# A change to a kernel

A Trainium2 kernel in raw Bass. Each change is traced through the code before it is run; then its result is given, and at the end why.

## The inputs

From the reference program:

~~~python
D_MODEL = 1024
BATCH = 1
SEQ = 512
DEPTH = 1
CHUNK = 64
HEAD_DIM = 64
N_HEADS_FOX = 8
N_HEADS_CHUNK = 8
WIDTH_FOX = N_HEADS_FOX * HEAD_DIM
WIDTH_CHUNK = N_HEADS_CHUNK * HEAD_DIM
LEFT_CHUNKS = 8
BAND_CHUNKS = LEFT_CHUNKS + 1
REL_CLIP = 128
Q_BLOCK = 128
D_FF = 2816
CONV_WIDTH = 3
LN_EPS = 1e-5
N_MOD = 6
PROJ_SIZES = (WIDTH_FOX, WIDTH_FOX, WIDTH_FOX, N_HEADS_FOX,
              WIDTH_CHUNK, WIDTH_CHUNK, WIDTH_CHUNK, D_MODEL, D_MODEL)
PROJ_COLS = sum(PROJ_SIZES)
DEPTH_2 = 2
N_MIXERS = 2
N_META = 16
N_HEADS = 16
QK_NOPE_DIM = 64
QK_ROPE_DIM = 32
QK_HEAD_DIM = QK_NOPE_DIM + QK_ROPE_DIM
V_HEAD_DIM = 64
Q_LORA_RANK = 384
KV_LORA_RANK = 256
ROPE_THETA = 10000.0
POOL_WINDOWS = (2, 4, 8, 16)
N_POOL_GROUPS = len(POOL_WINDOWS)
POOL_GROUP_DIM = D_MODEL // N_POOL_GROUPS
NORM_EPS = 1e-6
N_MLA_LAYERS = len(range(0, DEPTH_2, N_MIXERS))
N_POOL_LAYERS = DEPTH_2 - N_MLA_LAYERS
_drawn_inputs = setup_inputs
def setup_inputs(seed=0):
    out = dict(first_inputs(seed))
    for name, value in second_inputs(seed + 1).items():
        if name != "x":
            out[name + "_2"] = value
    return out
def setup_inputs(seed=0):
    import zlib
    import numpy as np
    out = dict(_drawn_inputs(seed))
    spreads = {}
    factors = {'rel_bias': 2.98, 'conv_b': 5.038, 'b_ada': 2.886, 'ffn_conv_b_2': 5.217}
    for name, (base, spread) in spreads.items():
        noise = np.random.default_rng([zlib.crc32(name.encode()), seed]).standard_normal(out[name].shape)
        drawn = base * np.exp(spread * noise) if base else spread * noise
        out[name] = __import__('jax').numpy.asarray(drawn.astype(out[name].dtype))
    for name, factor in factors.items():
        out[name] = (out[name] * factor).astype(out[name].dtype)
    return out
~~~

## The kernel

This version passes the check below. Parts that the changes do not touch are left out, as marked.

~~~python
from contextlib import ExitStack
import concourse.bass as bass
from concourse import mybir
P = 128
D = 1024
KD = D // P
S1 = 512
META = 16
S2 = S1 + META
H1 = 8
H2 = 16
FF = 2816
# ... lines 13 to 19 left out
BLK = 1024
C_PAD = P - META
SHIFT = 16
RING = 4
# ... lines 24 to 30 left out
STAGES = [
# ... lines 32 to 37 left out
BLK0, _n = {}, 0
for _name, _b, _t in STAGES:
    BLK0[_name] = _n
# ... lines 41 to 52 left out
NB = {name: b for name, b, _ in STAGES}
FULL0, FREE0, _f, _u = {}, {}, 0, [0, 0, 0, 0]
TAILS = {"wo": (1, 4), "down_b": (1, 4), "pool": (0, 8), "down_c": (1, 4)}
# ... lines 56 to 59 left out
TAIL_N = {name: j for j, name in enumerate(TAILS)}
TAIL0 = {name: sum(n for _, n in list(TAILS.values())[:j]) for name, j in TAIL_N.items()}
def tiles_in(name, k, before=None):
    return sum(1 for n, _, p in BATCH[name][:before] for j in range(n) if (p + j) % 4 == k)
# ... lines 64 to 86 left out
COL2 = 512 - HALF2
HALVES = ((0, HALF2), (HALF2, S2))
FIRST = {"up_c": META - 2, "down_c": META}
# ... lines 90 to 92 left out
for _name, _w in [("c", 8), ("b_ada", 48), ("ln1_g", 8), ("ln1_b", 8), ("ln2_g", 8), ("ln2_b", 8),
                  ("b_f", 1), ("qk_scale", 4), ("rel_far", 8), ("sel", 8),
                  ("mix_pre", 16), ("mix_post", 16), ("ffn_pre", 16), ("ffn_post", 16),
                  ("q_norm", 3), ("kv_norm", 2), ("pool_scale", 8), ("eps", 2),
                  ("cnt", 64), ("conv", 3 * 4 * 2 * KF)]:
    VEC[_name] = _v
    _v += _w
NVEC = _v
SET_UP = 14
# ... lines 102 to 107 stand in the diff
            return ctx.enter_context(nc.sbuf_tensor(name, [P, cols], dt))
        def region(*tensors):
            with ExitStack() as over:
                return [over.enter_context(nc.sbuf_tensor(n, [P, c], dt)) for n, c, dt in tensors]
        def sem(name):
            return ctx.enter_context(nc.semaphore(name))
        X = sb("X", KD * S2)
        w_raw = sb("w_raw", RING * BLK)
        w_hi = sb("w_hi", RING * BLK, F32R)
        w_lo = sb("w_lo", RING * BLK, F32R)
        work = sb("work", 4 * S2)
        RS = sb("RS", S2)
# ... lines 120 to 123 left out
        ones = sb("ones", P)
# ... lines 125 to 134 left out
        (m_out,) = region(("m_out", KD * S2, F32))
# ... lines 136 to 166 left out
        PS = ctx.enter_context(nc.psum_tensor("PS", [P, 4, 2 * 512], F32))
        w_in = [sem(f"w_in{i}") for i in range(RING)]
        w_hi_ok, w_lo_ok = sem("w_hi_ok"), sem("w_lo_ok")
        w_used = sem("w_used")
        full = sem("full")
        free = [sem(f"free{i}") for i in range(4)]
# ... lines 173 to 185 left out
        sq4_ok, sum4_ok = sem("sq4_ok"), sem("sum4_ok")
# ... lines 187 to 205 left out
        pieces_ok = sem("pieces_ok")
# ... lines 207 to 212 left out
        tail_ok, sqm_ok, sum_ok = halves("tail_ok"), halves("sqm_ok"), halves("sum_ok")
        mo_a = sem("mo_a")
        ln2_ok, r02_ok, rs2_ok = halves("ln2_ok"), halves("r02_ok"), halves("rs2_ok")
        wm_ok, xh_ok, sqx_ok = halves("wm_ok"), halves("xh_ok"), halves("sqx_ok")
# ... lines 217 to 227 left out
        def half(s, name=None):
            return max(HALVES[s][0], FIRST.get(name, 0)), HALVES[s][1]
        def hf(t, k, s, name=None):
            a, b = half(s, name)
            return t[:, k * S2 + a:k * S2 + b]
        def psum_half(k, s, name=None):
            a, b = half(s, name)
            return PS[:, k, COL2 + a:COL2 + b]
# ... lines 236 to 312 left out
        def v1(name, i):
            c = VEC[name]
            if isinstance(i, int):
                return vec[:, c + i:c + i + 1]
            return vec[:, ds(i + c, 1)]
        def wtile(t, slot, kk, m, cols=4):
            o = slot * BLK + (kk * cols + m) * P
            return t[:, o:o + P]
# ... lines 321 to 346 left out
        def wait_half_out(eng, name, s, i):
            if s == 0:
                eng.wait_ge(mo_a, TAIL0[name] + i + 1)
            else:
                bi, g = (i // 4, 0) if name == "pool" else (0, 1)
                wait_out(eng, name, bi, i % 4, g)
# ... lines 353 to 413 left out
        TURNED = (slice(64, P), slice(0, 64))
# ... lines 415 to 455 left out
        def _(sp):
            for k in range(KD):
                sp.dma_start(X[:, k * S2 + META:(k + 1) * S2], xT[k]).then_inc(x_in[k], 16)
            def load_w(n, slot, at=None):
                if at is None:
                    at = n if n > BLK0["forget"] else (n + 1) % (BLK0["forget"] + 1)
                sp.wait_ge(w_lo_ok, n + 1)
                sp.dma_start(w_raw[:, slot * BLK:(slot + 1) * BLK],
                             stream[ds(at, 1)].rearrange("a p c -> p (a c)")).then_inc(w_in[slot], 16)
            def load_ada(n, slot):
                if isinstance(n, int) and n < KD:
                    pass
                elif isinstance(n, int) and n < 3 * KD:
                    c, k = divmod(n - KD, KD)
                    if k in ADA_PE:
                        sp.wait_ge(ada_pe, c * len(ADA_PE) + ADA_PE.index(k) + 1)
                    else:
                        sp.wait_ge(ada_used, c * ADA_DVE + k + 1)
                else:
                    sp.wait_ge(ada_used, n + (2 * ADA_DVE - 3 * KD + 1))
# ... lines 476 to 489 left out
            with sp.Fori(0, 2) as g:
# ... lines 491 to 500 left out
            n0 = BLK0["merge"] + RING
            for n in range(24, n0):
                load_w(n, n % 4)
            n1 = n0 + -n0 % 4
            for n in range(n0, n1):
                load_w(n, n % 4)
            with sp.Fori(0, (NBLK - n1) // 4) as g:
                for j in range(4):
                    load_w(g * 4 + (n1 + j), j, g * 4 + (n1 + j))
            for n in range(NBLK - NBLK % 4, NBLK):
# ... lines 511 to 518 stand in the diff
        def _(pe):
            cnt_ = {"sq": 0, "norm": 0}
            pe.sem_inc(w_used, RING)
            pe.sem_inc(pt_full, 2)
            def spans(T, name=None):
                return [(0, S1, 0)] if T == S1 else [(*half(s, name), COL2) for s in range(2)]
            def mm3(out, w_h, w_l, x_h, x_l, cuts, start, stop):
                last = None
                for i, (w, x) in enumerate(((w_l, x_h), (w_h, x_l), (w_h, x_h))):
                    for a, b, c0 in cuts:
                        last = pe.matmul(out[:, c0 + a:c0 + b], w, x[:, a:b], start=start and i == 0,
                                         stop=stop and i == 2)
                return last
            def begin(name, batch, i, g):
                pe.wait_ge(free[(BATCH[name][batch][2] + i) % 4], free_before(name, batch, i, g) + 1)
            def batch(name, bi, g, n, blocks, tiles, kks, cols, x, T, h_ready=None, between=None, place=None):
                done = 0
                for bi_, b in enumerate(blocks):
# ... lines 537 to 539 left out
                    for m in range(tiles):
# ... lines 541 to 544 left out
                        for k in range(kk):
# ... lines 546 to 548 left out
                            xh, xl = x(kt)
# ... lines 550 to 554 left out
                    last.then_inc(w_used, 1)
# ... lines 556 to 580 left out
            def attention1():
                def scores(n):
# ... lines 583 to 592 left out
                    for j, (l, r) in enumerate(((q_lo, kh), (q_hi, kl), (q_hi, kh))):
                        for par in range(2):
                            rows = slice(64 * par, 64 * par + 64)
# ... lines 596 to 639 left out
                for n in range(STEPS1):
                    p, i = divmod(n, NQ1)
                    if n + 1 < STEPS1:
                        if n == 0:
                            pe.wait_ge(free[1], FREE0["merge"][1] + 1)
                        scores(n + 1)
                    if n == 0:
                        pe.wait_ge(free[2], FREE0["merge"][2] + 1)
                    else:
                        if n == 1:
                            pe.wait_ge(free[3], FREE0["merge"][3] + 1)
# ... lines 651 to 657 left out
            def attention2():
# ... lines 659 to 680 left out
                def turn_over(p, t):
# ... lines 682 to 685 left out
                    for j in range(i + 1):
                        k0, kn = KEYS2[j]
# ... lines 688 to 760 left out
            with pe.Fori(0, 2) as g:
                for b in range(4):
# ... lines 763 to 776 left out
                    last.then_inc(w_used, 1)
            pe.wait_ge(free[0], FREE0["merge"][0] + 1)
# ... lines 779 to 800 left out
            def half_block(name, b, s, rows, k0, x, start, stop, begin_tile=None, told=0, teller=None, h_wait=None,
# ... lines 802 to 806 left out
                for m in range(4):
                    if begin_tile is not None:
                        begin_tile(m)
                    for k in range(rows):
                        if m == 0 and h_wait is not None:
                            h_wait(k0 + k)
                        xh, xl = x(k0 + k)
# ... lines 814 to 843 left out
            def spread(name, s, i):
                l = NORMS1[name]
                pe.wait_ge(dg1_ok, 2 * value1(l, s, i))
                pe.matmul(spread1(i, s), ones[:, :], diag1(i, s), start=True, stop=True).then_inc(row1_ok, 1)
# ... lines 848 to 855 left out
            def tail1(name, x, rows, ready):
                nb = NB[name]
                n0 = BLK0[name] + nb
                done = 0
                for b in range(nb - 4):
                    slot = (n0 + b) % RING
                    w_ready(n0 + b)
                    for m in range(4):
                        if b == 0:
                            begin(name, 0, m, 1)
                        for k in range(rows[b]):
                            if m == 0:
                                ready(done + k)
                            xh, xl = x(done + k)
                            last = mm3(PS[:, m, :], wtile(w_hi, slot, k, m), wtile(w_lo, slot, k, m), xh, xl,
                                       CUTS1, b == 0 and k == 0, False)
                    last.then_inc(w_used, 1)
                    done += rows[b]
                r0 = done
# ... lines 875 to 885 left out
                for s in range(2):
                    done = r0
                    for i in range(4):
# ... lines 889 to 893 left out
                        if s:
                            last.then_inc(w_used, 1)
# ... lines 896 to 899 left out
            def head1(name, before, x, cuts=None):
# ... lines 901 to 908 left out
                for s in range(2):
# ... lines 910 to 915 left out
                    for b in range(4):
# ... lines 917 to 920 left out
                        if s:
                            last.then_inc(w_used, 1)
                    if s == 0:
                        spread_last(before, 1)
            def bank_free(name, slot, s):
                wait_half_out(pe, name, s, TAILS[name][1] - 4 + slot)
            def sum_squares(name, s):
                j, n = TAIL_N[name], TAILS[name][1]
                bank_free(name, 0, s)
                if n == 4:
                    pe.wait_ge(sum4_ok, (1, 2, None, 3)[j])
                    pe.matmul(psum_half(0, s, name), ones[:, :], hf(RS, 0, s, name), start=True, stop=False)
                for m in range(n):
                    pe.wait_ge(sqm_ok[s], TAIL0[name] + m + 1)
# ... lines 935 to 940 stand in the diff
                        bank_free(name, 1, s)
                    pe.wait_ge(sqx_ok[s], TAIL_N[name] * KD + k + 1)
                    last = pe.matmul(psum_half(1, s), ones[:, :], hf(sqx, k, s), start=k == 0, stop=k == KD - 1)
                if k == KD - 1:
                    last.then_inc(sum_ok[s], 1)
            def tail(name, x, rows):
                nb = NB[name]
                n0 = BLK0[name] + nb
                r0 = sum(rows[:nb - 4])
                if nb > 4:
                    done = 0
                    for b in range(nb - 4):
                        slot = (n0 + b) % RING
                        w_ready(n0 + b)
                        for m in range(4):
                            if b == 0:
                                begin(name, 0, m, 1)
                            for k in range(rows[b]):
                                xh, xl = x(done + k)
                                last = mm3(PS[:, m, :], wtile(w_hi, slot, k, m), wtile(w_lo, slot, k, m), xh, xl,
                                           spans(S2, name), b == 0 and k == 0, False)
                        last.then_inc(w_used, 1)
# ... lines 963 to 969 stand in the diff
                                          told=(4 - s) * final, teller=tail_ok[s],
                                          aside=(lambda m: sum_squares(name, 0) if m == 2 else None)
                                          if s and b == nb - 4 else None)
# ... lines 973 to 978 stand in the diff
                        if s == 0:
                            bank_free(before, m, 0)
                        else:
                            begin(name, 0, m, 0)
                    def h_wait(k):
                        pe.wait_ge(hh_ok[s], h_base + k + 1)
# ... lines 985 to 989 left out
                    if s:
                        last.then_inc(w_used, 1)
            def pool_rows(i, k):
# ... lines 993 to 995 left out
                last = pe.matmul(PS[0:tn, z, o:o + 256], X[:, k * S2 + t0:k * S2 + t0 + tn], w_raw[:, w:w + 256],
                                 start=k % 2 == 0, stop=k % 2 == 1)
                if i == 4 and k % 4 == 3:
                    last.then_inc(w_used, 1)
                elif i < 4 and k == KD - 1:
                    last.then_inc(zt_ok, 1)
            def pool_norm(s, k):
                pe.wait_ge(sqx_ok[s], TAIL_N["down_b"] * KD + k + 1)
# ... lines 1004 to 1007 left out
                if k == KD - 1:
                    last.then_inc(sum_ok[s], 1)
            def pool_tiles(s):
                for k in range(KD):
                    if s == 0 and k % 4 == 0:
                        pe.wait_ge(w_hi_ok, BLK0["pool"] + k // 4 + 1)
                    pe.wait_ge(xh_ok[s], TAIL_N["down_b"] * KD + k + 1)
# ... lines 1015 to 1033 left out
            def pool_square(s, m):
                pe.wait_ge(sqm_ok[s], TAIL0["pool"] + m + 1)
                last = pe.matmul(psum_half(0, s), ones[:, :], hf(sqx, m, s), start=m == 0, stop=m == 7)
                if m == 7:
                    last.then_inc(sum_ok[s], 1)
            def pool_half(s):
# ... lines 1040 to 1042 left out
                for m in range(8):
                    if s == 0 and m >= 2:
                        pe.wait_ge(mo_a, TAIL0["pool"] + m - 2 + 1)
                    elif s and m == 2:
                        pe.wait_ge(mo_a, TAIL0["pool"] + 8)
# ... lines 1048 to 1063 left out
                    last.then_inc(tail_ok[s], 1)
# ... lines 1065 to 1094 left out
            for g in range(2):
                for b in range(4):
# ... lines 1097 to 1101 left out
                    for j in range(2):
# ... lines 1103 to 1106 left out
                        for k in range(3):
                            pe.wait_ge(h_ok, KD + k + 1)
                            xh, xl = cx(0)(k)
                            last = mm3(PS[:, m, :], wtile(w_hi, slot, k, j, 2), wtile(w_lo, slot, k, j, 2),
                                       xh, xl, spans(S2), k == 0, k == 2)
                        last.then_inc(full if j == 0 else w_used, 1)
            pe.wait_ge(h_ok, KD + 5)
            for b in range(2):
                slot = (BLK0["uk"] + b) % RING
                pe.wait_ge(w_lo_ok, BLK0["uk"] + b + 1 + RING)
                for m in range(4):
                    begin("uk", b, m, 0)
                    for k in range(2):
                        xh, xl = cx(3)(k)
# ... lines 1121 to 1124 left out
                last.then_inc(w_used, 1)
            for b in range(2):
# ... lines 1127 to 1139 left out
                last.then_inc(w_used, 1)
            for k in range(4):
                pe.wait_ge(free[k], FREE0["wo"][k] + 1)
# ... lines 1143 to 1156 left out
            sum_squares("wo", 1)
            head("up_b", "wo", 0, 0)
            head("up_b", "wo", 1, 0)
            ffn2("up_b", "down_b", KF)
            pool_tiles(0)
            pool_tiles(1)
            pool_half(0)
            pool_half(1)
# ... lines 1165 to 1171 stand in the diff
            gp.sem_inc(fin_ok, 2)
            def lower(n, slot):
                gp.wait_ge(w_hi_ok, n + 1)
                o = slice(slot * BLK, (slot + 1) * BLK)
                gp.tensor_tensor(w_lo[:, o], w_raw[:, o], w_hi[:, o].bitcast(F32), ALU.subtract)\
                  .then_inc(w_lo_ok, 1)
            def lower_pieces(name, a=0, b=RING, told=True):
                for n in range(BLK0[name] + a, BLK0[name] + b):
                    gp.wait_ge(w_hi_ok, n + 1)
                    for j in range(4):
                        o = slice(n % RING * BLK + j * 256, n % RING * BLK + (j + 1) * 256)
                        ins = gp.tensor_tensor(w_lo[:, o], w_raw[:, o], w_hi[:, o].bitcast(F32), ALU.subtract)
                    if told:
                        ins.then_inc(w_lo_ok, 1)
                if not told:
                    ins.then_inc(pieces_ok, 1)
# ... lines 1188 to 1305 left out
            def add_x(name, s):
                j = TAIL_N[name]
                for k in range(KD):
                    gp.wait_ge(wm_ok[s], j * KD + k + 1)
                    x = hf(X, k, s, name)
                    gp.tensor_tensor(x, x, hf(work, k % 2, s, name), ALU.add).then_inc(xh_ok[s], 1)
            lower_blocks(BLK0["wo"] + RING, BLK0["up_b"])
            lower_ahead("up_b")
            add_x("wo", 1)
            lower_blocks(BLK0["up_b"] + RING, BLK0["pool"])
            lower_pieces("up_c", 0, 2, False)
            gp.wait_ge(pieces_ok, 1)
            gp.wait_ge(w_used, BLK0["pool"] + 2 + RING)
            gp.sem_inc(w_lo_ok, 4)
# ... lines 1320 to 1325 stand in the diff
            chain = Chain(act_, act)
            act_.sem_inc(p_ok, 2)
            def log_and_exp():
                act_.preload_act_table_set("natural_log_exp_and_others")
            def copy(out, in_, scale=1.0):
                return act_.activation(out, in_, ACT.Copy, scale=scale)
            def upper(name, b, g=0):
                n = BLK0[name] + b
                slot = n % RING
                per = NB[name]
                act_.wait_ge(w_in[slot], g * (16 * per // RING) + 16 * (n // RING + 1))
                act_.wait_ge(w_used, g * per + (n + 1))
                if isinstance(g, int) and BLK0["uq"] <= n + g * per < BLK0["uk"]:
                    for i, ((out, _), (_, raw)) in enumerate(zip(doubled(w_hi, n, slot), doubled(w_raw, n, slot))):
                        ins = copy(out, raw)
                        if i == 3:
                            ins.then_inc(w_hi_ok, 1)
                else:
                    o = slice(slot * BLK, (slot + 1) * BLK)
                    copy(w_hi[:, o], w_raw[:, o]).then_inc(w_hi_ok, 1)
# ... lines 1346 to 1376 left out
            def deviation(n, T, eps, bank=0, t=None):
                ln, r0 = t if t is not None else (ht(work, 2, T), ht(work, 3, T))
                act_.wait_ge(n_sq_used, cnt_["sq"])
                cnt_["ln"] += 1
                act_.activation(ln, psumT(bank, T), ACT.Ln, bias=v1("eps", eps), scale=1.0 / (n * P)).then_inc(n_ln, 1)
                act_.wait_ge(n_ln, cnt_["ln"])
                act_.activation(r0, ln, ACT.Exp, scale=-0.5).then_inc(n_r0, 1)
            def take_first(name):
# ... lines 1385 to 1387 left out
                def take(_):
                    for m in range(4):
                        wait_tile(act_, name, 0, m)
                        tile = full_row(m_out, m, name)
                        copy(tile, PS[:, m, COL2 + FIRST.get(name, 0):COL2 + S2]).then_inc(out_sem(name, 0, m), 1)
# ... lines 1393 to 1397 left out
            def upper_ahead(before, name, i):
# ... lines 1399 to 1401 left out
                act_.wait_ge(w_used, BLK0[before] + 1 + RING)
                o = slice(slot * BLK, (slot + 1) * BLK)
                copy(own_room[name][0][:, o], w_raw[:, o]).then_inc(w_hi_ok, 1)
            def last_uppers(name):
                for b in range(RING, NB[name]):
                    upper(name, b, 1)
            def next_upper(name, i):
                upper(name, NB[name] + i, 1)
            def take_half(name, s):
                if s == 0:
                    act_.wait_ge(sum4_ok, cnt_["four"])
# ... lines 1413 to 1419 stand in the diff
                                scale=1.0 / D).then_inc(ln2_ok[s], 1)
                act_.wait_ge(ln2_ok[s], c)
                act_.activation(hf(work, 3, s, name), hf(work, 2, s, name), ACT.Exp, scale=-0.5)\
                    .then_inc(r02_ok[s], 1)
            def square_x(name, s, tiles=range(KD)):
                for k in tiles:
                    act_.wait_ge(xh_ok[s], TAIL_N[name] * KD + k + 1)
                    act_.activation(hf(sqx, k, s), hf(X, k, s), ACT.Square).then_inc(sqx_ok[s], 1)
            def round_h(s, base, k):
                act_.wait_ge(th_ok[s], base + k + 1)
                copy(hf(H_hi, k, s), hf(work, k % 2, s)).then_inc(hi_ok[s], 1)
            def grow_pool(b):
# ... lines 1432 to 1434 left out
                for kk in range(4):
                    w = w_raw[:, slot * BLK + kk * 256:slot * BLK + (kk + 1) * 256]
                    ins = copy(w, w, v1("mix_pre", KD + 4 * b + kk))
                ins.then_inc(w_hi_ok, 1)
            def root_pool(s):
                act_.wait_ge(sum_ok[s], 4)
                act_.activation(zcol(s, 1), zstat(s), ACT.Ln, bias=v1("eps", 1), scale=1.0 / D).then_inc(ln2_ok[s], 1)
                act_.wait_ge(ln2_ok[s], 4)
                act_.activation(zcol(s, 2), zcol(s, 1), ACT.Exp, scale=-0.5).then_inc(r02_ok[s], 1)
            def take_z(i):
                s, tn = (0, POOL_TILES[0][i][1]) if i < 3 else (1, POOL_TILES[1][i - 3][1])
                act_.wait_ge(rs2_ok[s], 4)
# ... lines 1447 to 1449 left out
                copy(z_tile(i)[0:tn], PS[0:tn, z_psum(i), :], zroot(i)[0:tn]).then_inc(zh_ok, 1)
            def square_out(s, m):
                wait_half(act_, "pool", s, m)
                act_.activation(hf(sqx, m, s), pool_ps(m, s), ACT.Square, scale=v1("pool_scale", m))\
                    .then_inc(sqm_ok[s], 1)
            def take_out(m):
                copy(hf(m_out, m, 1), pool_ps(m, 1), v1("pool_scale", m)).then_inc(free[m % 4], 1)
            def split(n, T, hi, scale=None, shift=None):
                for k in range(n):
# ... lines 1459 to 1465 left out
                    copy(hi(k), ht(work, k % 2, T)).then_inc(t_hi, 1)
            def round_q1(p, i):
                copy(q_hi[:, i * QB:(i + 1) * QB], q_raw1(p, i)).then_inc(qh_ok, 1)
            def round_k1(p):
                copy(k_part1(k_hi, p), k_raw1(p)).then_inc(kh_ok, 1)
# ... lines 1471 to 1476 left out
            def attention1():
# ... lines 1478 to 1484 left out
                def weights(n):
# ... lines 1486 to 1488 left out
                    copy(pt_part1(n, 0), pt_psum1(n, 0)).then_inc(pt1_act, 1)
                def take_out(p):
                    act_.wait_ge(ot1_full, p + 1)
                    copy(o_split1(p, 0), o_turned1()).then_inc(o1_hi, 1)
# ... lines 1493 to 1504 left out
            def stage_head(p, par, j):
                name = ("q", "k")[j]
                copy(head_part(name, par, 1), head_raw(name, p, par)).then_inc(stg_hi, 1)
            def attention2():
# ... lines 1509 to 1523 left out
                def round_o(p):
                    act_.wait_ge(fin_ok, p * 2 + 4)
                    copy(OK_hi[:, ds(p * S2 + SHIFT, S2)], O2[:, :]).then_inc(o_hi, 1)
                def weights(p, t, first):
# ... lines 1528 to 1531 left out
                    copy(pt2(par, 0, 0, QB), PS[:, 2, 512 * (t % 2):512 * (t % 2) + QB]).then_inc(pt0_ok, 1)
# ... lines 1533 to 1596 left out
            def root1(l, s, second):
# ... lines 1598 to 1605 left out
                ln, r0 = (12, 13) if second else (4, 5)
# ... lines 1607 to 1688 left out
            def take_v(g, _):
                for m in range(4):
                    wait_tile(act_, "v", 0, m, g)
                    copy(V_all[:, ds(g * (H1 * V_HEAD) + m * (2 * H1 * V_HEAD), H1 * V_HEAD)]
                         .rearrange("p (h c) -> p h c", c=V_HEAD)[:, :, 0:64],
                         psum1(m).rearrange("p (h c) -> p h c", c=64)).then_inc(free[m], 1)
            loop("v", 2, take_v)
            attention1()
            def take_merge(g, bi):
                for m in range(4):
# ... lines 1699 to 1706 left out
                    if bi == 3:
                        act_.wait_ge(a_ok, g * 4 + (4 + m + 1))
                        copy(mg_hi[:, ds((g * 4 + m) * S1, S1)], acc[:, m * S1:(m + 1) * S1]).then_inc(mh_ok, 1)
# ... lines 1710 to 1720 left out
            def behind_up():
                act_.wait_ge(meta_ok, 3)
                act_.activation(RS[:, 160:176], RS[:, 144:160], ACT.Ln).then_inc(meta_ok, 1)
                act_.wait_ge(meta_ok, 4)
                act_.activation(RS[:, 176:192], RS[:, 160:176], ACT.Exp, scale=-0.5).then_inc(meta_ok, 1)
                act_.wait_ge(meta_ok, 5 + KD)
                copy(metas(H_hi), RS[:, 256:256 + KD * META].rearrange("p (k t) -> p k t", k=KD)).then_inc(meta_ok, 1)
# ... lines 1728 to 1730 left out
            act_.wait_ge(w_used, BLK0["dqkv"] + RING)
# ... lines 1732 to 1757 left out
            def take_uqs(g, bi):
                take_uq(g, bi, 0)
                if (g, bi) == (0, 1):
                    for k in range(2):
                        cnt_["t"] += 1
                        act_.wait_ge(t_ok, cnt_["t"])
                        copy(ht(c_hi, 3 + k, S2), ht(K2, 2 + k, S2)).then_inc(t_hi, 1)
# ... lines 1765 to 1769 left out
            def take_uk(bi):
                for m in range(4):
                    wait_tile(act_, "uk", bi, m)
                    copy(ht(K2, 4 * bi + m, S2), psum2(m)).then_inc(out_sem("uk", bi, m), 1)
                if bi == 0:
                    for par, rows in enumerate(TURNED):
                        act_.wait_ge(kr_ok, 2 * par + 2)
                        copy(k2_hi[rows, par * S2:(par + 1) * S2], kr[rows, :]).then_inc(rope_hi, 1)
# ... lines 1778 to 1783 left out
            for k in range(4):
                act_.wait_ge(free[k], FREE0["wo"][k] + 1)
# ... lines 1786 to 1833 left out
            root(0, 5)
# ... lines 1835 to 1837 left out
                if m >= 3:
                    square_x("pool", 0, (m - 3,))
            square_x("pool", 0, range(5, KD))
            before_up("pool", KD, "up_c")
            ffn("up_c", "down_c", S2, 2, 2 * KF)
            take_half("down_c", 0)
# ... lines 1844 to 1849 stand in the diff
            chain = Chain(v, dve)
            for k in range(4):
                v.sem_inc(free[k], 1)
            v.sem_inc(o_ok, 2)
            v.sem_inc(midl_ok, 1)
            v.sem_inc(a_ok, 4)
# ... lines 1856 to 1867 left out
            def norm(n, T, eps, src=None, xc=None, bank=0, t=None):
                if xc is not None:
                    less_mean(n, T, src, xc)
                cnt_["r0"] += 1
                a, b, r0 = t if t is not None else (ht(work, 0, T), ht(work, 1, T), ht(work, 3, T))
                rs = RS[:, 0:T]
                v.wait_ge(n_ln, cnt_["r0"])
                chain.done(v.tensor_scalar(b, psumT(bank, T), 1.0 / (n * P), eps, ALU.mult, ALU.add))
                v.wait_ge(n_r0, cnt_["r0"])
# ... lines 1877 to 1880 left out
                v.scalar_tensor_tensor(rs, a, 1.5, r0, ALU.add, ALU.mult).then_inc(n_rs, 1)
                v.wait_ge(n_rs, cnt_["r0"])
# ... lines 1883 to 1893 left out
            v.memset(ones[:, :], 1.0).then_inc(set_up, 1)
# ... lines 1895 to 1950 left out
            def weigh_xc(k):
                x = ht(XC, k)
                v.scalar_tensor_tensor(x, x, modp[:, 8 + k:9 + k], RS[:, 0:S1], ALU.mult, ALU.mult).then_inc(t_ok, 1)
# ... lines 1954 to 1963 left out
            def take_qk(g):
                ada_part(2, g)
                for m in range(4):
                    wait_tile(v, "qk", 0, m, g)
                    v.tensor_scalar(QK[:, ds((g * 4 + m) * S1, S1)], psum1(m), v1("qk_scale", g), None, ALU.mult)\
                        .then_inc(free[m], 1)
# ... lines 1970 to 1990 left out
            v.tensor_scalar(fa, PS[0:8, 3, 0:S1], vec[0:8, VEC["b_f"]:VEC["b_f"] + 1], None, ALU.add)\
                .then_inc(free[3], 1)
# ... lines 1993 to 2198 left out
            def newton(s, r0, x, out):
                a, r0 = col1(s, 6), col1(s, r0)
# ... lines 2201 to 2238 left out
            def over1(l, s, k):
# ... lines 2240 to 2243 left out
                v.tensor_tensor(x, x, h1(RS, 0, s), ALU.mult).then_inc(z1_ok, 1)
# ... lines 2245 to 2297 left out
            def ffn(up, T, layer, y0, mid0, a=0):
                def body(g, psum=lambda m: psumT(m, T)):
                    for j in range(2):
                        for tap in range(2):
                            for m in (2 * j, 2 * j + 1):
# ... lines 2303 to 2311 left out
                                chain.done(ins) if tap == 0 else ins.then_inc(free[m], 1)
# ... lines 2313 to 2339 left out
            v.tensor_scalar(RS[:, 144:160], RS[:, 128:144], 1.0 / D, RMS_EPS, ALU.mult, ALU.add).then_inc(meta_ok, 1)
# ... lines 2341 to 2347 left out
            for k in range(KD):
                v.scalar_tensor_tensor(RS[:, 256 + k * META:256 + (k + 1) * META], X[:, k * S2:k * S2 + META],
                                       v1("mix_pre", k), RS[:, 208:224], ALU.mult, ALU.mult).then_inc(meta_ok, 1)
            v.wait_ge(meta_ok, 6 + KD)
            v.tensor_tensor(metas(H_lo), RS[:, 256:256 + KD * META].rearrange("p (k t) -> p k t", k=KD),
# ... lines 2353 to 2355 left out
            def scaled(src, gain, i0):
                return lambda k, out: v.scalar_tensor_tensor(out, src(k), v1(gain, i0 + k), RS[:, :],
                                                             ALU.mult, ALU.mult)
            def add_four(n4, name=None):
                v.wait_ge(sq4_ok, 4 * n4)
                w = [full_row(work, i, name) for i in range(4)]
                rs = full_row(RS, 0, name)
# ... lines 2363 to 2365 left out
                v.tensor_tensor(rs, rs, w[2], ALU.add).then_inc(sum4_ok, 1)
            def root(s, c, name=None):
                a_, b_, r0 = (hf(work, i, s, name) for i in (0, 1, 3))
                v.wait_ge(ln2_ok[s], c)
                chain.done(v.tensor_scalar(b_, psum_half((c + 1) % 2, s, name), 1.0 / D, RMS_EPS, ALU.mult, ALU.add))
                v.wait_ge(r02_ok[s], c)
                chain.done(v.scalar_tensor_tensor(a_, r0, -0.5, r0, ALU.mult, ALU.mult))
# ... lines 2373 to 2379 stand in the diff
                if TAILS[name][1] == 8 or k >= 4:
                    wait_half_out(v, name, s, k if TAILS[name][1] == 8 else k - 4)
                if k >= 2:
                    v.wait_ge(xh_ok[s], j * KD + k - 1)
                v.scalar_tensor_tensor(hf(work, k % 2, s, name), hf(m_out, k, s, name), v1(gain, i0 + k),
                                       hf(RS, 0, s, name), ALU.mult, ALU.mult).then_inc(wm_ok[s], 1)
            def weigh_and_add(name, s, gain, i0):
                j = TAIL_N[name]
                for k in range(KD + 1):
                    if k < KD:
                        weigh(name, s, gain, i0, k)
                    if k:
                        v.wait_ge(wm_ok[s], j * KD + k)
                        x = hf(X, k - 1, s, name)
                        v.tensor_tensor(x, x, hf(work, (k - 1) % 2, s, name), ALU.add).then_inc(xh_ok[s], 1)
            def make_h(s, base, i0, k):
                if k >= 2:
                    v.wait_ge(hh_ok[s], base + k - 1)
                v.scalar_tensor_tensor(hf(work, k % 2, s), hf(X, k, s), v1("ffn_pre", i0 + k), hf(RS, 0, s),
# ... lines 2399 to 2451 left out
            def root_pool(s):
                v.wait_ge(ln2_ok[s], 4)
                chain.done(v.tensor_scalar(zcol(s, 0), zstat(s), 1.0 / D, RMS_EPS, ALU.mult, ALU.add))
                v.wait_ge(r02_ok[s], 4)
                a, r0 = zcol(s, 3), zcol(s, 2)
# ... lines 2457 to 2460 left out
                v.scalar_tensor_tensor(zcol(s, 4), a, 1.5, r0, ALU.add, ALU.mult).then_inc(rs2_ok[s], 1)
                v.wait_ge(rs2_ok[s], 4)
# ... lines 2463 to 2477 left out
            def take_out(m):
                v.wait_ge(sqm_ok[0], TAIL0["pool"] + m + 1)
                v.tensor_scalar(hf(m_out, m, 0), pool_ps(m, 0), v1("pool_scale", m), None, ALU.mult).then_inc(mo_a, 1)
# ... lines 2481 to 2492 left out
            def take_uq(g, bi, j):
                m = BATCH["uq"][bi][2] + j
                o = (g * 8 + 2 * bi + j) * S2
                rows = TURNED[j]
                v.wait_ge(q_ok, g * 8 + (2 * bi + j + 1))
                v.scalar_tensor_tensor(Q2[rows, o:o + S2], PS[rows, m, COL2:COL2 + S2], (NOPE + ROPE) ** -0.5,
                                       cos_t[rows, :], ALU.mult, ALU.mult).then_inc(out_sem("uq", bi, j), 1)
# ... lines 2500 to 2544 left out
            root(0, 1)
            weigh_and_add("wo", 0, "mix_post", 0)
# ... lines 2547 to 2550 left out
            root(0, 3)
            weigh_and_add("down_b", 0, "ffn_post", 0)
            root(1, 3)
            weigh_and_add("down_b", 1, "ffn_post", 0)
# ... lines 2555 to 2558 left out
            root_pool(1)
            take_out(0)
            take_out(1)
            take_z(4)
            for m in range(2, 8):
                take_out(m)
            root(0, 5)
# ... lines 2566 to 2575 stand in the diff
    return a.reshape(-1, P).T
def weight_stream(np, w):
    out = np.zeros((NSTREAM, P, BLK), np.float32)
    at = [0]
    def put(block):
        flat = block.transpose(1, 0, 2).reshape(P, -1)
        out[at[0], :, :flat.shape[1]] = flat
        at[0] += 1
    def cut(m, c0, width, kk=2):
        m = rows(m[:, c0:c0 + width])
# ... lines 2586 to 2588 left out
    put(rows(w_in[:, 1536:1536 + P]))
# ... lines 2590 to 2600 left out
        both = np.stack([a, b], 2).reshape(D, 2 * FF)
# ... lines 2602 to 2690 left out
~~~

## The check

Each version is built for the chip and then run in the instruction-level simulator with its race detector on. The run must end, and the outputs must be finite and agree with the reference within bounds. A version can fail by a data race, a semaphore race, a deadlock, NaN or inf, wrong values, a read of memory that it has not written, or a refusal by the build. The simulator fills memory that was never written with NaN and refuses most reads of bytes that still belong to an earlier tile.

## Change 1, to the kernel above

~~~diff
--- before.py
+++ after.py
@@ -102,6 +102,7 @@
 ADA_ORDER = (1, 0, 2, 3, 4, 5)
 ADA_PE = (5, 6, 7)
 ADA_DVE = KD - len(ADA_PE)
+LAST_DVE = 5
 def program(nc, xT, meta, stream, ada, vecs, consts, rel, rope, yT):
     with ExitStack() as ctx:
         def sb(name, cols, dt=F32):
@@ -511,8 +512,11 @@
                 load_w(n, n % 4)
             for s in range(2):
                 a, b = max(META, HALVES[s][0]), HALVES[s][1]
-                for k in range(KD):
-                    sp.wait_ge(xh_ok[s], TAIL_N["down_c"] * KD + k + 1)
+                for k in (0, 1, 5, 2, 3, 6, 4, 7) if s else range(KD):
+                    if s and k >= LAST_DVE:
+                        sp.wait_ge(pieces_ok, (4, 6, 7)[k - LAST_DVE])
+                    else:
+                        sp.wait_ge(xh_ok[s], TAIL_N["down_c"] * KD + k + 1)
                     sp.dma_start(yT[k][:, a - META:b - META], X[:, k * S2 + a:k * S2 + b]).then_inc(out_done, 16)
             sp.wait_ge(out_done, 2 * 16 * KD)
         @block.tensor
@@ -935,6 +939,32 @@
                     last = pe.matmul(psum_half(0, s, name), ones[:, :], hf(work if n == 4 else sqx, m, s, name),
                                      start=n == 8 and m == 0, stop=m == n - 1)
                 last.then_inc(sum_ok[s], 1)
+            def sum_square(name, s, m):
+                if m == 0:
+                    bank_free(name, 0, s)
+                    pe.wait_ge(sum4_ok, (1, 2, None, 3)[TAIL_N[name]])
+                    pe.matmul(psum_half(0, s, name), ones[:, :], hf(RS, 0, s, name), start=True, stop=False)
+                pe.wait_ge(sqm_ok[s], TAIL0[name] + m + 1)
+                last = pe.matmul(psum_half(0, s, name), ones[:, :], hf(work, m, s, name), start=False, stop=m == 3)
+                if m == 3:
+                    last.then_inc(sum_ok[s], 1)
+            def last_tiles(name, x, rows):
+                nb = NB[name]
+                n0 = BLK0[name] + nb
+                for m in range(4):
+                    for b in (nb - 2, nb - 1):
+                        slot, k0 = (n0 + b) % RING, sum(rows[:b])
+                        for k in range(rows[b]):
+                            xh, xl = x(k0 + k)
+                            last = mm3(PS[:, m, :], wtile(w_hi, slot, k, m), wtile(w_lo, slot, k, m), xh, xl,
+                                       [(*half(1, name), COL2)], False, b == nb - 1 and k == rows[b] - 1)
+                        if m == 3:
+                            last.then_inc(w_used, 1)
+                    if m < 3:
+                        last.then_inc(tail_ok[1], 1)
+                    if m:
+                        sum_square(name, 1, m - 1)
+                sum_square(name, 1, 3)
             def sum_x_squares(name, s, tiles=range(KD)):
                 for k in tiles:
                     if k == 0:
@@ -963,7 +993,7 @@
                         done += rows[b]
                 for s in range(2):
                     done = r0
-                    for b in range(nb - 4, nb):
+                    for b in range(nb - 4, nb - 2 if s and name == "down_c" else nb):
                         first, final = b == 0, b == nb - 1
                         last = half_block(name, nb + b, s, rows[b], done, x, first, final,
                                           begin_tile=(lambda m: begin(name, 0, m, 1)) if first else None,
@@ -973,6 +1003,8 @@
                         if s:
                             last.then_inc(w_used, 1)
                         done += rows[b]
+                if name == "down_c":
+                    last_tiles(name, x, rows)
             def head(name, before, s, h_base):
                 for b in range(4):
                     def begin_tile(m):
@@ -1165,7 +1197,6 @@
             head("up_c", "pool", 0, KD)
             head("up_c", "pool", 1, KD)
             ffn2("up_c", "down_c", 2 * KF)
-            sum_squares("down_c", 1)
         @block.gpsimd
         def _(gp):
             gp.sem_inc(w_lo_ok, RING)
@@ -1320,6 +1351,20 @@
             lower_pieces("up_c", 2, 4)
             add_x("pool", 1)
             lower_blocks(BLK0["up_c"] + 4, NBLK)
+            def over_root(k):
+                m = hf(m_out, k, 1, "down_c")
+                gp.tensor_tensor(m, m, hf(RS, 0, 1, "down_c"), ALU.mult).then_inc(pieces_ok, 1)
+            def add_last(k, n):
+                gp.wait_ge(pieces_ok, n)
+                x = hf(X, k, 1, "down_c")
+                gp.tensor_tensor(x, x, hf(m_out, k, 1, "down_c"), ALU.add).then_inc(pieces_ok, 1)
+            gp.wait_ge(ln2_ok[1], 8)
+            over_root(5)
+            over_root(6)
+            add_last(5, 2)
+            over_root(7)
+            add_last(6, 3)
+            add_last(7, 5)
         @block.scalar
         def _(act_):
             cnt_ = {"sq": 0, "xc": 0, "ln": 0, "t": 0, "four": 0}
@@ -1413,7 +1458,8 @@
                 for i in range(4):
                     wait_half(act_, name, s, i)
                     act_.activation(hf(work, i, s, name), psum_half(i, s, name), ACT.Square).then_inc(sqm_ok[s], 1)
-                    copy(hf(m_out, i + 4, s, name), psum_half(i, s, name)).then_inc(free[i] if s else mo_a, 1)
+                    gain = v1("ffn_post", KD + 4 + i) if s and name == "down_c" and 4 + i >= LAST_DVE else 1.0
+                    copy(hf(m_out, i + 4, s, name), psum_half(i, s, name), gain).then_inc(free[i] if s else mo_a, 1)
             def root(s, c, name=None):
                 act_.wait_ge(sum_ok[s], c)
                 act_.activation(hf(work, 2, s, name), psum_half((c + 1) % 2, s, name), ACT.Ln, bias=v1("eps", 1),
@@ -1844,6 +1890,8 @@
             root(0, 7, "down_c")
             take_half("down_c", 1)
             root(1, 7, "down_c")
+            act_.wait_ge(rs2_ok[1], 7)
+            copy(hf(RS, 0, 1, "down_c"), psum_half(1, 1, "down_c")).then_inc(ln2_ok[1], 1)
         @block.vector
         def _(v):
             cnt_ = {"r0": 0, "mean": 0, "hi": 0}
@@ -2373,7 +2421,11 @@
                 chain.wait()
                 chain.done(v.tensor_tensor(a_, a_, b_, ALU.mult))
                 chain.wait()
-                v.scalar_tensor_tensor(hf(RS, 0, s, name), a_, 1.5, r0, ALU.add, ALU.mult).then_inc(rs2_ok[s], 1)
+                last = s == 1 and name == "down_c"
+                if last:
+                    wait_half_out(v, name, 1, 1)
+                v.scalar_tensor_tensor(psum_half(1, 1, name) if last else hf(RS, 0, s, name), a_, 1.5, r0,
+                                       ALU.add, ALU.mult).then_inc(rs2_ok[s], 1)
                 v.wait_ge(rs2_ok[s], c)
             def weigh(name, s, gain, i0, k):
                 j = TAIL_N[name]
@@ -2566,10 +2618,25 @@
             weigh_and_add("pool", 0, "mix_post", KD)
             before_up("pool", "mix_post", KD, KD, KD, KD)
             ffn("up_c", S2, 2, 88, 2 * KF, FIRST["down_c"])
+            def last_adds():
+                name, j = "down_c", TAIL_N["down_c"]
+                wait_half_out(v, name, 1, 3)
+                for k in range(LAST_DVE + 1):
+                    if k < LAST_DVE:
+                        if k >= 2:
+                            v.wait_ge(xh_ok[1], j * KD + k - 1)
+                        v.scalar_tensor_tensor(psum_half(2 + k % 2, 1, name), hf(m_out, k, 1, name),
+                                               v1("ffn_post", KD + k), psum_half(1, 1, name), ALU.mult, ALU.mult)\
+                            .then_inc(wm_ok[1], 1)
+                    if k:
+                        v.wait_ge(wm_ok[1], j * KD + k)
+                        x = hf(X, k - 1, 1, name)
+                        v.tensor_tensor(x, x, psum_half(2 + (k - 1) % 2, 1, name), ALU.add).then_inc(xh_ok[1], 1)
             add_four(3, "down_c")
-            for s in range(2):
-                root(s, 7, "down_c")
-                weigh_and_add("down_c", s, "ffn_post", KD)
+            root(0, 7, "down_c")
+            weigh_and_add("down_c", 0, "ffn_post", KD)
+            root(1, 7, "down_c")
+            last_adds()
 def rows(a):
     return a.reshape(-1, P, a.shape[-1])
 def columns(a):
~~~

### Trace

1. Hunks in order.
 - `LAST_DVE = 5`: a new constant.
 - sp: the half-1 output order becomes `(0, 1, 5, 2, 3, 6, 4, 7)`, with k≥5 waiting on `pieces_ok` at 4, 6, 7.
 - pe: adds `sum_square` and `last_tiles` (PS slots 0..3, half 1; `w_used`, `tail_ok[1]`, `sqm_ok[1]`, `sum_ok[1]`).
 - `tail`: for down_c half 1 the last two blocks leave the loop and `last_tiles` is called.
 - pe end: drops `sum_squares("down_c", 1)`.
 - gp: adds `over_root` and `add_last` on `m_out`, RS and X, using `pieces_ok`.
 - act: `take_half` applies a gain to m_out 5..7; after `root(1, 7)` comes a copy from PS slot 1 half 1 to RS, incrementing `ln2_ok[1]`.
 - dve: the last `root` writes PS slot 1 half 1; `last_adds` uses PS slots 2 and 3 as scratch.

2. Bank geometry. `PS` is `[P, 4, 1024]` fp32, which is 4 KiB per slot, or two 2 KiB banks. `COL2 = 512 - HALF2`, so half 0 ends at column 512 and half 1 starts there. `psum_half(k, 1)` therefore lies wholly in bank 2k+1: slots 0, 1, 2, 3 give banks 1, 3, 5, 7.

3. Does the reordered PE work keep its accumulation groups? Blocks nb-4 and nb-3 run as before. `last_tiles` then does blocks nb-2 and nb-1 for m=0 (bank 1), m=1 (bank 3), and so on, with start False and stop on the last row. The `start=True` in `sum_square(name, 1, 0)` clears bank 1 only, after the matmuls of m=1. It is held by `bank_free(name, 0, s)`, which waits on `free[0]`, incremented by the ACT copy of tile 0. Tiles 2 and 3 accumulate in banks 5 and 7, which the clear does not reach. This closes.

4. Do the counts on `w_used` and `tail_ok[1]` survive? Block nb-2 increments at m=3, then nb-1 at m=3: two increments, as the removed loop iterations gave. `tail_ok[1]` gets 3, for m=0, 1, 2, matching the old `told=(4 - s) * final` = 3; tile 3 is told through `w_used`, and the body of `wait_half` is left out. No weight block follows the last stage, so the later release of nb-2 blocks no load. The s=0 pass on the same queue ran those blocks earlier, so their weights are ready.

5. Can PE and ACT wait in a circle? After m=1, PE waits for `sqm_ok[1]` at TAIL0+1 and for `free[0]`. ACT reaches `take_half("down_c", 1)` after `root(0, 7)`, which needs `sum_ok[0]`; that comes from the aside at block nb-4, before `last_tiles`. Tile 0 has been told by then. `sum_square` 1 follows m=2, 2 follows m=3, then 3. No cycle.

6. The `pieces_ok` arithmetic. The `told=False` call brings it to 1. Then over_root(5) gives 2, over_root(6) 3, add_last(5, 2) 4, over_root(7) 5, add_last(6, 3) 6, add_last(7, 5) 7. Each add waits for at least its own product: 2, 3, 5. SP waits 4, 6, 7 for k=5, 6, 7. Correct. In-order completion on one engine is already leaned on by `lower_pieces`, where only the last of four pieces increments.

7. Values for k=5..7. The ACT copy multiplies by `v1("ffn_post", KD + 4 + i)` for i=1, 2, 3, GP multiplies by RS and adds into X. Squares still come from unscaled PSUM. DVE takes k=0..4 with gain `KD + k` and the root from bank 3. Every tile is weighted exactly once. GP operands are all SBUF, so its lack of PSUM access is respected.

8. `ln2_ok[1]` reaches 7 at the Ln of `root(1, 7)` and 8 at the new copy. GP waits 8, so RS half 1 is written before `over_root` reads it. The old RS contents are read by PE's first sum matmul, before `sum_ok[1]` = 7, so the overwrite is safe.

9. DVE operand legality. `scalar_tensor_tensor(psum_half(2 + k % 2...), m_out, gain, psum_half(1, 1))` has one PSUM tensor input and an fp32 PSUM output; the add has X from SBUF and one PSUM input. Both keep the Trainium skill's limit of one PSUM tensor input for VectorE (PSUM page). The scratch is reused at k=2 only after `xh_ok[1]` reaches j*KD+1, so the earlier add has finished. Tile 2's bank is empty once `free[3]` is seen, because ACT copies tile 2 before tile 3.

10. Who touches bank 3 at the end? DVE writes it in `root` after `wait_half_out(v, name, 1, 1)`, then increments `rs2_ok[1]` to 7. Two readers are released by that same value:
 - ACT: `act_.wait_ge(rs2_ok[1], 7)` then `copy(hf(RS, 0, 1, "down_c"), psum_half(1, 1, "down_c"))`.
 - DVE: `v.wait_ge(rs2_ok[s], c)`, then `wait_half_out(v, name, 1, 3)`, then the multiply with `psum_half(1, 1, name)` as input for k=0..4.
 Does anything order them? The copy signals `ln2_ok[1]` = 8, which only GP waits for. DVE's wait on `free[3]` refers to ACT's copy of tile 3, which precedes ACT's Ln and so is already satisfied. Nothing holds DVE until the ACT copy ends, nor ACT until the multiplies end.

11. Is a pair of reads harmless? The Trainium skill's PSUM page says that ScalarE and VectorE on one bank and quadrant at the same time raise `PSUM_COLLISION`, reads against reads included, with no arbitration. Both cover all 128 partitions of bank 3, so every quadrant is shared. The unchanged code respects this: `norm` waits `n_ln` before reading the bank that ACT's Ln reads, and `root` waits `ln2_ok` before `psum_half`, although `b_` does not use the Ln result. The new pair lacks such a wait.

12. Other ACT/DVE pairs: DVE's scratch banks 5 and 7 have no ACT access after `free[3]`. Bank 1 is read by DVE after `ln2_ok[1]` = 7, when ACT is done with it. These are clean.

13. Weighing. Counts, arithmetic, accumulation and operand rules hold. The one fault is the unordered pair on bank 3, which both engines enter directly after the same `rs2_ok[1]` value, on practically every schedule. It alters no data dependency, so the residual doubt is whether the detector reports two reads. The forecast is a PSUM bank conflict between the ACT copy and the first multiply of `last_adds`.

Verdict before the run: it fails with a data race (chance of passing: 17 in 100).

### Result

The version failed with a data race.

~~~text
PsumBankConflict: PSUM bank conflict (core 0): DVE READ(PS) and the earlier Activation READ(PS) both use PSUM bank 3, partitions 0-31, and nothing orders them: the earlier instruction is Activation instruction #1346 and engine DVE is only synchronized with Activation instructions through #1345.
Prior Instruction I-13005 : ACT Activation wait:S[rs2_ok_b]>=7 out=[dt.float32@RS_set+272:[[528, 128], [1, 256]]] in=[dt.float32@PS_set+1536:[[4096, 128], [1, 256]], 0, 1, 0] func=ActivationFunctionType.Copy  update:S[ln2_ok_b]++1
Current Instruction I-15685 : DVE TensorScalarPtr wait:S[free3]>=70 out=[dt.float32@PS_set+2560:[[4096, 128], [1, 256]]] in=[dt.float32@m_out_set+272:[[4224, 128], [1, 256]], dt.float32@vec_set+165:[[780, 128], [1, 1]], dt.float32@PS_set+1536:[[4096, 128], [1, 256]]] op0=AluOpType.mult reverse0=False op1=AluOpType.mult reverse1=False apply_transpose=False is_tensor_scalar_addr=False is_scalar_tensor_tensor=True is_tensor_tensor_scan=False negate_second_output=False  update:S[wm_ok_b]++1
~~~

## Trying a fix

Steps 10 and 11 found this. Activation #1346 (I-13005) is the bank 3 copy into RS, and DVE I-15685 is the first multiply in `last_adds`. Its `free3` wait of 70 reaches only through #1345. The copy's own signal, `ln2_ok[1]` = 8, must hold DVE.

~~~diff
--- before.py
+++ after.py
@@ -2622,4 +2622,5 @@
                 name, j = "down_c", TAIL_N["down_c"]
                 wait_half_out(v, name, 1, 3)
+                v.wait_ge(ln2_ok[1], 8)
                 for k in range(LAST_DVE + 1):
                     if k < LAST_DVE:
~~~

The value 8 comes only when the ACT copy completes, so all DVE accesses in `last_adds` follow the last ACT access to bank 3. The copy waits for `rs2_ok[1]` at 7, which `root` increments before this new wait, so no circle forms. No count changes. The remaining risk is a fault that the stop hid, in the GP chain on `pieces_ok` or the reordered SP output, but both counts add up. Chance of passing: 88 in 100.

The patched version passed the check.

The run confirms that the added wait on `ln2_ok[1]` at 8 closes the reported pair and that no second fault was hidden behind it in the simulator; the patched version was not run on a chip. It is a cure: even the k=0 multiply reads bank 3.

The patch gives up the overlap of Activation's copy with that multiply. Holding the copy until the multiplies end would also separate the readers, but would make GpSimd's `over_root` wait for the multiplies too.

One phrase in the try is false, "Its `free3` wait of 70 reaches only through #1345": `free[3]` is raised by the tile 3 copy, before the Ln and the Exp, so #1345 is likely the Exp behind `r02_ok`.

## Why change 1 failed

The deciding rule is in the Trainium skill, on its PSUM page: ScalarE and VectorE on one bank and quadrant at the same time collide, two reads included. A chip would be harmed when the two overlap, by an error status and mostly wrong read data (not run). Before the change, the last `root` kept its result in RS and Activation had no copy of it, so that value was read from no bank. The bank with the sum of squares was read by both engines, but there `v.wait_ge(ln2_ok[s], c)` puts the DVE read after Activation's Ln.

The trace in hindsight. Steps 10 and 11 decided it, and both hold. The result settles step 13's doubt: two reads are reported.

Steps 4 and 5 lean on the left-out bodies of `wait_half` and `half_block`; step 6 assumes no further `pieces_ok` increment in left-out lines; step 8 takes `ln2_ok[1]` = 7 on the same footing. The patched version keeps those counts and passes in the simulator.

To carry over. When a value moves into PSUM, check that a wait orders any two accesses that different engines make to that bank and quadrant, two reads and disjoint columns included; sharing the writer's semaphore orders neither reader after the other.
